# A change to a kernel

A Trainium2 kernel in raw Bass. Each change is traced through the code before it is run; then its result is given, and at the end why.

## The inputs

From the reference program:

~~~python
D_MODEL = 1024
BATCH = 1
SEQ = 256
DEPTH = 1
HEAD_DIM = 64
DIFF_WIDTH = D_MODEL // 2
DIFF_V_DIM = 2 * HEAD_DIM
N_DIFF_HEADS = DIFF_WIDTH // DIFF_V_DIM
MOBA_WIDTH = D_MODEL - DIFF_WIDTH
N_MOBA_HEADS = MOBA_WIDTH // HEAD_DIM
MIX_WIDTH = DIFF_WIDTH + MOBA_WIDTH
DQ_COLS = N_DIFF_HEADS * 2 * HEAD_DIM
DK_COLS = N_DIFF_HEADS * 2 * HEAD_DIM
DV_COLS = N_DIFF_HEADS * DIFF_V_DIM
MQ_COLS = N_MOBA_HEADS * HEAD_DIM
MK_COLS = N_MOBA_HEADS * HEAD_DIM
MV_COLS = N_MOBA_HEADS * HEAD_DIM
IN_WIDTH = DQ_COLS + DK_COLS + DV_COLS + MQ_COLS + MK_COLS + MV_COLS
Q_BLOCK = 128
MOBA_Q_BLOCK = 64
MOBA_BLOCK = 256
MOBA_TOPK = 3
N_BUCKETS = 32
MAX_DISTANCE = 128
N_BIAS_HEADS = N_DIFF_HEADS + N_MOBA_HEADS
N_GROUPS = 4
EXPERTS_PER_GROUP = 8
N_EXPERTS = N_GROUPS * EXPERTS_PER_GROUP
EXPERT_TOPK = 2
EXPERT_FF = D_MODEL // 2
EPS = 1e-6
NEG = -1e30
kernel_name = "hymba_diff_moba_hmoe_block"
_drawn_inputs = setup_inputs
def setup_inputs(seed: int = 0) -> dict:
    key = jax.random.key(seed)
    ks = jax.random.split(key, 24)
    f32 = jnp.float32
    nrm = lambda k, shape, s: jax.random.normal(k, shape, f32) * s
    gain = lambda k, shape: 1.0 + 0.05 * jax.random.normal(k, shape, f32)
    d = D_MODEL
    return {
        "x": nrm(ks[0], (BATCH, SEQ, d), 1.0),
        "c": nrm(ks[1], (BATCH, d), 1.0),
        "w_ada": nrm(ks[2], (DEPTH, d, 6 * d), 0.5 * d ** -0.5),
        "b_ada": nrm(ks[3], (DEPTH, 6 * d), 0.01),
        "pre_mix_gain": gain(ks[4], (DEPTH, d)),
        "post_mix_gain": gain(ks[5], (DEPTH, d)),
        "pre_ffn_gain": gain(ks[6], (DEPTH, d)),
        "post_ffn_gain": gain(ks[7], (DEPTH, d)),
        "w_in": nrm(ks[8], (DEPTH, d, IN_WIDTH), d ** -0.5),
        "lambda_q1": nrm(ks[9], (DEPTH, HEAD_DIM), 0.1),
        "lambda_k1": nrm(ks[10], (DEPTH, HEAD_DIM), 0.1),
        "lambda_q2": nrm(ks[11], (DEPTH, HEAD_DIM), 0.1),
        "lambda_k2": nrm(ks[12], (DEPTH, HEAD_DIM), 0.1),
        "diff_head_gain": gain(ks[13], (DEPTH, DIFF_V_DIM)),
        "w_out": nrm(ks[14], (DEPTH, MIX_WIDTH, d), MIX_WIDTH ** -0.5),
        "rel_bias": nrm(ks[15], (N_BUCKETS, N_BIAS_HEADS), 0.5),
        "w_group": nrm(ks[16], (DEPTH, d, N_GROUPS), d ** -0.5),
        "b_group": nrm(ks[17], (DEPTH, N_GROUPS), 0.01),
        "w_expert": nrm(ks[18], (DEPTH, d, N_EXPERTS), d ** -0.5),
        "b_expert": nrm(ks[19], (DEPTH, N_EXPERTS), 0.01),
        "w_gate": nrm(ks[20], (DEPTH, N_EXPERTS, d, EXPERT_FF), d ** -0.5),
        "w_up": nrm(ks[21], (DEPTH, N_EXPERTS, d, EXPERT_FF), d ** -0.5),
        "w_down": nrm(ks[22], (DEPTH, N_EXPERTS, EXPERT_FF, d), EXPERT_FF ** -0.5),
    }
def setup_inputs(seed=0):
    import zlib
    import numpy as np
    out = dict(_drawn_inputs(seed))
    spreads = {}
    factors = {'post_ffn_gain': 4.15,
     'lambda_q1': 8.0,
     'lambda_k1': 2.767,
     'b_group': 3.262,
     'b_expert': 2.959}
    for name, (base, spread) in spreads.items():
        noise = np.random.default_rng([zlib.crc32(name.encode()), seed]).standard_normal(out[name].shape)
        drawn = base * np.exp(spread * noise) if base else spread * noise
        out[name] = jnp.asarray(drawn.astype(out[name].dtype))
    for name, factor in factors.items():
        out[name] = (out[name] * factor).astype(out[name].dtype)
    return out
~~~

## The kernel

This version passes the check below. Parts that the changes do not touch are left out, as marked.

~~~python
import math
from contextlib import ExitStack
import concourse.bass as bass
from concourse import mybir
P = 128
SEQ, D = 256, 1024
TT = SEQ // P
DC = D // P
HEAD = 64
N_DIFF, N_MOBA = 4, 8
N_BIAS = N_DIFF + N_MOBA
PAIRS = N_DIFF + N_MOBA // 2
N_BUCKETS, MAX_DISTANCE = 32, 128
N_GROUPS, PER_GROUP = 4, 8
N_EXPERTS = N_GROUPS * PER_GROUP
FF = D // 2
FC = FF // P
EPS, NEG = 1e-6, -1e30
LAMBDA_INIT = 0.8 - 0.6 * math.exp(-0.3 * 0)
UW = 2048
RING = 12
AHEAD = 2
UPE = 6
SPLITS = 4
SLOTS = 64
PASSES = SEQ // SLOTS
def prologue_units():
    units = [("ada", 0, k) for k in range(DC)]
    ada2 = [("ada", a, k) for a in (1, 2) for k in range(DC)]
    for b in range(6):
        units += [("win", b, 0), ("win", b, 1)]
        n = 3 if b < 4 else 2
        units += ada2[:n]
        ada2 = ada2[n:]
    return units + [("wout", u, 0) for u in range(4)]
UNITS = prologue_units()
BASE = len(UNITS)
UNIT_AT = {u: n for n, u in enumerate(UNITS)}
def on_tensor(unit):
    return unit[0] == "ada" and unit[1] == 0 and unit[2] % 2 == 1
ADA_ORDER = [u for u in UNITS if u[0] == "ada" and not on_tensor(u)]
FIRST_ADA = DC // 2
def slot_of(n):
    return n % RING
def uses_of(n):
    return n // RING + 1
def buckets():
    exact = N_BUCKETS // 2
    def bucket(d):
        if d < exact:
            return d
        return min(exact + int(math.log(d / exact) / math.log(MAX_DISTANCE / exact) * (N_BUCKETS - exact)),
                   N_BUCKETS - 1)
# ... lines 54 to 60 left out
def build(nc, x, c, w_ada, b_ada, pre_mix_gain, post_mix_gain, pre_ffn_gain, post_ffn_gain, w_in,
# ... lines 62 to 64 left out
    ALU, ACT, AX = mybir.AluOpType, mybir.ActivationFunctionType, mybir.AxisListType
    ctx = ExitStack()
    with ctx:
        def sb(name, shape, dt=f32, at=ctx):
            return at.enter_context(nc.sbuf_tensor(name, shape, dt))
        def sem(name):
            return ctx.enter_context(nc.semaphore(name))
        W, WL = [], []
        for slot in range(RING):
            with nc.sbuf_tensor(f"W{slot}", [P, UW], f32) as w:
                W.append(w)
            WL.append(sb(f"WL{slot}", [P, UW], f32r))
        X = sb("X", [P, TT, D])
        Hn = sb("Hn", [P, TT, D])
        G2 = sb("G2", [P, D])
# ... lines 80 to 83 left out
        before = sb("before", [P, P])
# ... lines 85 to 88 left out
        st = sb("st", [P, 64])
# ... lines 90 to 93 left out
        LE = N_EXPERTS + 1
        PG = sb("PG", [P, LE, 2, TT])
# ... lines 96 to 103 left out
        S = sb("S", [P, 2, 2, 3 * P], at=early)
        PT = sb("PT", [P, 2, 3 * P], at=early)
# ... lines 106 to 111 left out
        MOD = sb("MOD", [P, 6 * D], at=early)
# ... lines 113 to 115 left out
        sq = MOD[:, 0:D]
        diag = MOD[:, D:2 * D].rearrange("p (n q) -> p n q", n=N_DIFF * TT)
        WH = sb("WH", [P, SPLITS, UW], f32r)
        H3 = sb("H3", [P, 3, TT, D], bf16)
        GU = sb("GU", [P, 2 * FF])
        XT = sb("XT", [P, DC, 2, SLOTS], f32r)
        SG = sb("SG", [P, FC * SLOTS])
        HID = sb("HID", [P, FC, SLOTS])
        HT = sb("HT", [P, FC, 2, SLOTS], f32r)
        YH = sb("YH", [P, D], f32r)
        YL = sb("YL", [P, D], f32r)
        OH = sb("OH", [P, 2, TT, 2 * SLOTS], bf16)
        OG = sb("OG", [P, 2, TT, 2 * SLOTS])
        ST = sb("ST", [P, 2, SEQ], f32r)
        gcol = sb("gcol", [P, 2])
        junk = W[0][:, 0:D]
        PS = ctx.enter_context(nc.psum_tensor("PS", [P, 8, 512], f32))
        OUT = PS[:, 0:4, :].rearrange("p (t n) f -> p t (n f)", t=TT)
        ACC = PS[:, 4:8, :].rearrange("p (t n) f -> p t (n f)", t=TT)
        line_dram = nc.dram_tensor("line_dram", [N_BIAS, 3 * P], f32).ap()
# ... lines 136 to 142 left out
        stat_sq, stat_std, stat_inv = sem("stat_sq"), sem("stat_std"), sem("stat_inv")
        h_ready, hT_mm, hT_ready = sem("h_ready"), sem("hT_mm"), sem("hT_ready")
# ... lines 145 to 149 left out
        out_mm, x2_ready, logit_mm, dve_step = (sem(n) for n in ("out_mm", "x2_ready", "logit_mm", "dve_step"))
# ... lines 151 to 160 left out
        cur_ready, pass_shift, final_row, stored = sem("cur_ready"), sem("pass_shift"), sem("final_row"), sem("stored")
        gained, warm = sem("gained"), sem("warm")
        block = ctx.enter_context(nc.Block())
        def projection_bank(b, half):
            return 2 * (b % 2) + half if b < 3 else half
        def value_bank(g):
            return 6 + g % 2 if g < N_DIFF else 6
        def output_chunk(g):
            return g if g < N_DIFF else 4 + g
        def by_pairs(eng, pair):
            pair(0)
            with eng.Fori(1, N_EXPERTS // 2) as i:
                pair(i)
        def all_passes(eng, one_pass):
            one_pass(0)
            most = eng.value_load(maxcnt[0:1, 0:1], min_val=0, max_val=SEQ)
            for p in range(1, PASSES):
                with eng.If(most > SLOTS * p):
                    one_pass(p)
        def experts_before(i, odd, p):
            return i * 2 + (odd + N_EXPERTS * p)
        def units_before(i, odd, p, u):
            return i * (2 * UPE) + (UPE * odd + u + N_EXPERTS * UPE * p)
        def turn_in_pass(i, odd):
            return odd if isinstance(i, int) else 2
        def ahead(i, odd, u, p):
            return isinstance(i, int) and odd == 0 and u < SPLITS and p == 0
        def ring_slot(odd, u):
            return slot_of(BASE + UPE * odd + u)
        def unit_source(e, u):
            if u < 4:
                w = (w_gate, w_up)[u // 2]
                v = w.rearrange("l e (h k p) f -> h (l e) p k f", p=P, h=2)[u % 2]
            else:
                v = w_down.rearrange("l e (h k p) f -> h (l e) p k f", p=P, h=2)[u - 4]
            return v[bass.ds(e, 1)].rearrange("a p k f -> p (a k) f")
        @block.sync
        def _(sp):
            def load(n, source):
                k = source.shape[1]
                sp.dma_start(W[slot_of(n)][:].rearrange("p (k f) -> p k f", k=k), source).then_inc(unit_in[slot_of(n)], 16)
            def wait_reader(n):
                kind, a, b = UNITS[n]
                if on_tensor(UNITS[n]):
                    sp.wait_ge(ada_mm, b // 2 + 1)
                elif kind == "ada":
                    sp.wait_ge(ada_used, ADA_ORDER.index(UNITS[n]) + 1)
                elif kind == "win":
                    sp.wait_ge(win_used, 2 * (a + 1))
                else:
                    sp.wait_ge(out_mm, TT)
            for n, (kind, a, b) in enumerate(UNITS):
                if n >= RING:
                    wait_reader(n - RING)
                elif n >= AHEAD:
                    sp.wait_ge(unit_in[n - AHEAD], 16)
                if kind == "ada":
                    load(n, w_ada[0, b * P:(b + 1) * P, a * UW:(a + 1) * UW].rearrange("p (k f) -> p k f", k=1))
                elif kind == "win":
                    load(n, w_in[0].rearrange("(h k p) n -> h p k n", h=2, p=P)[b][:, :, a * 512:(a + 1) * 512])
                else:
                    load(n, w_out[0].rearrange("(h k p) n -> h p k n", h=4, p=P)[a])
            def stream(p):
                first = 32 * p * UPE
                for u in range(2 * UPE):
                    if p == 0:
                        wait_reader(BASE + u - RING)
                    else:
                        sp.wait_ge(split_used, first + u + 1 - RING)
                    load(BASE + first + u, unit_source(u // UPE, u % UPE))
                with sp.Fori(1, N_EXPERTS // 2) as i:
                    for u in range(2 * UPE):
                        sp.wait_ge(split_used, i * (2 * UPE) + (first + u + 1 - RING))
                        load(BASE + u, unit_source(i * 2 + u // UPE, u % UPE))
            stream(0)
            sp.wait_ge(placed, 1)
            most = sp.value_load(maxcnt[0:1, 0:1], min_val=0, max_val=SEQ)
            for p in range(1, PASSES):
                with sp.If(most > SLOTS * p):
                    stream(p)
            out_v = out[0].rearrange("(t p) d -> p t d", p=P)
            for part in range(2 * TT):
                t, cols = part // 2, slice(part % 2 * 512, part % 2 * 512 + 512)
                sp.wait_ge(final_row, part + 1)
                sp.dma_start(out_v[:, t, cols], Hn[:, t, cols]).then_inc(stored, 16)
            sp.wait_ge(stored, 16 * 2 * TT)
        @block.gpsimd
        def _(pool):
# ... lines 249 to 259 left out
            nc.gpsimd.iota(num32[:], pattern=[[0, TT], [1, N_EXPERTS]], base=-64, channel_multiplier=0,
                           allow_small_or_imprecise_dtypes=True).then_inc(consts, 1)
            nc.gpsimd.memset(MOD[:, 2 * D:], 0.0).then_inc(rest_zero, 1)
            nc.gpsimd.memset(line[:], NEG).then_inc(pool_step, 1)
            pool.wait_ge(pool_step, 2)
            pool.wait_ge(tab_in, 16)
            spread = buckets()
            for lo, hi, b in spread:
                nc.gpsimd.tensor_scalar(line[:, 255 - hi:256 - lo], ones[0:N_BIAS, 0:1].to_broadcast([N_BIAS, hi - lo + 1]),
                                        tabT[:, b:b + 1], None, ALU.mult).then_inc(table_set, 1)
            pool.wait_ge(table_set, len(spread))
            pool.dma_start(line_dram, line[:]).then_inc(line_out, 16)
# ... lines 272 to 275 left out
            nc.gpsimd.tensor_copy(ident16[:], ident[:]).then_inc(consts, 1)
            nc.gpsimd.tensor_tensor(stack2[:], ident[:, 0:SLOTS], ident[:, SLOTS:P], ALU.add).then_inc(consts, 1)
            pool.wait_ge(inv_rms, 1)
            n = N_DIFF * TT
            nc.gpsimd.tensor_tensor(diag, ident[:].rearrange("p (o q) -> p o q", o=1).to_broadcast([P, n, P]),
                                    st[:, 56:56 + n].rearrange("p (n o) -> p n o", o=1).to_broadcast([P, n, P]),
                                    ALU.mult).then_inc(diag_ready, 1)
            pool.wait_ge(gain_in, 48)
            pool.wait_ge(mod_row, 2)
            nc.gpsimd.tensor_tensor(MOD[:, 2 * D:3 * D], MOD[:, 2 * D:3 * D], gain[:, 1, :], ALU.mult).then_inc(gained, 1)
            pool.wait_ge(mod_row, 4)
            nc.gpsimd.tensor_tensor(MOD[:, 4 * D:5 * D], MOD[:, 4 * D:5 * D], gain[:, 2, :], ALU.mult).then_inc(gained, 1)
            pool.wait_ge(mod_row, 5)
            nc.gpsimd.tensor_tensor(G2[:], G2[:], MOD[:, 5 * D:], ALU.mult).then_inc(gained, 1)
            def column(e, buf):
                nc.gpsimd.tensor_copy(cur[:, buf, :, :], PG[:, bass.ds(e, 1), :, :].rearrange("p e a t -> p (e a) t")).then_inc(cur_ready, 1)
            def prepare(e, buf, m, n):
                pool.wait_ge(cur_ready, m)
                if not isinstance(n, int) or n:
                    pool.wait_ge(onehot_ready, n * (2 * TT))
                column(e + 1, 1 - buf)
                for t in range(TT):
                    nc.gpsimd.tensor_scalar(OH[:, buf, t, :], slot_no[:], cur[:, buf, 0, t:t + 1], None,
                                            ALU.is_equal).then_inc(onehot_ready, 1)
                for t in range(TT):
                    nc.gpsimd.tensor_scalar(OG[:, buf, t, :], slot_no[:], cur[:, buf, 0, t:t + 1],
                                            cur[:, buf, 1, t:t + 1], ALU.is_equal, ALU.mult).then_inc(onehot_ready, 1)
            def one_pass(p):
                at = (N_EXPERTS + 1) * p
# ... lines 305 to 320 left out
        def _(act):
            def broadcast(row, n):
                return bass.AP(row.tensor, row.offset, [[0, P], [1, n]])
            with nc.allow_non_contiguous_dma(reason="small columns"):
                act.dma_start(cT[:], c.rearrange("b (k p) -> p (b k)", p=P)).then_inc(c_in, 16)
                act.dma_start(tabT[:], rel_bias.rearrange("b h -> h b")).then_inc(tab_in, 16)
                act.wait_ge(mod_zero, 1)
                act.dma_start(MOD[0:1, 0:2 * D], b_ada[:, 0:2 * D]).then_inc(ada_b_in, 16)
                act.dma_start(X[:], x[0].rearrange("(t p) d -> p t d", p=P)).then_inc(x_in, 16)
                act.dma_start(gain[:, 0, :], broadcast(pre_mix_gain, D)).then_inc(pre_gain_in, 16)
                act.wait_ge(c_in, 16)
                nc.scalar.activation(cS[:], cT[:], ACT.Silu).then_inc(c_silu, 1)
                act.wait_ge(rest_zero, 1)
                act.dma_start(MOD[0:1, 2 * D:], b_ada[:, 2 * D:]).then_inc(ada_b_rest, 16)
            def root_mean(n, source, squares):
                nc.scalar.activation(squares, source, ACT.Square, accum_out=st[:, n:n + 1]).then_inc(stat_sq, 1)
                act.wait_ge(stat_sq, n + 1)
                nc.scalar.activation(st[:, n:n + 1], st[:, n:n + 1], ACT.Sqrt, bias=epsb[:], scale=1.0 / D).then_inc(stat_std, 1)
            act.wait_ge(x_in, 16)
            act.wait_ge(consts, 1)
            for t in range(TT):
                root_mean(t, X[:, t, :], Hn[:, t, :])
            act.wait_ge(ada_mm, DC // 2)
            nc.scalar.copy(MOD[:, 0:D], PS[:, 0:2, :].rearrange("p b f -> p (b f)")).then_inc(mod_row, 1)
            def bias_matrix(b):
                act.wait_ge(toe_mm, b + 1)
                nc.scalar.copy(toe[:, 2 * b:2 * b + 2, :], PS[:, 4 + b % 4, :].rearrange("p (h j) -> p h j", h=2)).then_inc(toe_ready, 1)
# ... lines 348 to 353 left out
            def projection(half):
                b, h = half // 2, half % 2
                act.wait_ge(win_used, half + 1)
                bank = PS[:, projection_bank(b, h), :]
                if b in (2, 5):
                    nc.scalar.copy(Hn[:, h, (b // 3) * 512:(b // 3) * 512 + 512], bank).then_inc(proj_ready, 1)
                else:
                    chunk = {0: 0, 1: 4, 3: 8, 4: 12}[b] + 2 * h
                    nc.scalar.mul(qkT[:, chunk:chunk + 2, :], bank.rearrange("p (s t) -> p s t", t=SEQ),
                                  HEAD ** -0.5 if b in (0, 3) else 1.0).then_inc(proj_ready, 1)
            def exps(g):
                act.wait_ge(negmax, 2 * (g + 1))
                for m in range(2):
                    for t, cols in ((0, slice(0, P)), (1, slice(P, 3 * P))):
                        col = 16 + 8 * (g % 2) + 2 * t + m
                        nc.scalar.activation(S[:, g % 2, m, cols], S[:, g % 2, m, cols], ACT.Exp,
                                             bias=st[:, col:col + 1],
                                             accum_out=st[:, col + 4:col + 5]).then_inc(exp_ready, 1)
            def transposed(g):
                act.wait_ge(pt_mm, g + 1)
                if g:
                    act.wait_ge(pv_mm, g)
                maps = 1 if g < N_DIFF else 2
                nc.scalar.copy(PT[:, 0:maps, :], PS[:, 4:4 + maps, 0:3 * P]).then_inc(pt_ready, 1)
            def outputs(g):
                act.wait_ge(pv_mm, g + 1)
                y = PS[:, value_bank(g), 0:SEQ]
                nc.scalar.copy(qkT[:, output_chunk(g), :], y).then_inc(y_ready, 1)
                if g < N_DIFF:
                    nc.scalar.activation(sq[:, g * SEQ:(g + 1) * SEQ], y, ACT.Square).then_inc(y_ready, 1)
            with nc.allow_non_contiguous_dma(reason="small columns"):
                for n, row in enumerate((lambda_q1, lambda_q2, lambda_k1, lambda_k2)):
# ... lines 386 to 388 left out
                act.dma_start(gain[:, 2, :], broadcast(pre_ffn_gain, D)).then_inc(gain_in, 16)
                act.dma_start(G2[:], broadcast(post_ffn_gain, D)).then_inc(gain_in, 16)
                act.dma_start(wr[:, :, 0:N_GROUPS], w_group[0].rearrange("(k p) n -> p k n", p=P)).then_inc(router_in, 16)
                act.dma_start(wr[:, :, N_GROUPS:], w_expert[0].rearrange("(k p) n -> p k n", p=P)).then_inc(router_in, 16)
# ... lines 393 to 402 left out
            act.wait_ge(lam_sum, 1)
            nc.scalar.activation(st[:, 10:12], st[:, 8:10], ACT.Exp).then_inc(lam_exp, 1)
            exps(0)
            for j in range(6):
# ... lines 407 to 415 left out
            for g in range(N_DIFF, PAIRS):
                transposed(g)
                if g == 4:
                    exps(5)
                if g + 2 < PAIRS:
                    exps(g + 2)
                if g == 4:
                    act.wait_ge(sq_mm, 1)
                    nc.scalar.activation(st[:, 56:64], PS[:, 7, 0:N_DIFF * TT], ACT.Sqrt, bias=epsb[:],
                                         scale=1.0 / (2 * HEAD)).then_inc(rms_ready, 1)
                part = g - 2
                act.wait_ge(mod_mm, part - 1)
                into = MOD[:, part * D:(part + 1) * D]
                if part == 4:
                    nc.scalar.activation(into, PS[:, 0:2, :].rearrange("p b f -> p (b f)"), ACT.Identity,
                                         bias=ones[:, 0:1]).then_inc(mod_row, 1)
                else:
                    nc.scalar.copy(into, PS[:, 0:2, :].rearrange("p b f -> p (b f)")).then_inc(mod_row, 1)
                outputs(g)
            nc.scalar.activation(st[:, 14:15], epsb[:], ACT.Sqrt).then_inc(warm, 1)
            act.wait_ge(pv_mm, PAIRS)
            act.wait_ge(gained, 3)
            for u in range(SPLITS):
                act.wait_ge(unit_in[ring_slot(0, u)], 16 * uses_of(BASE + u))
                nc.scalar.copy(WH[:, u, :], W[ring_slot(0, u)][:]).then_inc(hi_ready, 1)
            def h2_transposed(t):
                for g in (2 * t, 2 * t + 1):
                    act.wait_ge(hT_mm, 4 + g + 1)
                    nc.scalar.copy(hT[:, 4 * (g % 2):4 * (g % 2) + 4, t * P:(t + 1) * P],
                                   PS[:, 4 + g, :].rearrange("p (k t) -> p k t", k=4)).then_inc(hT_ready, 1)
            for t in range(TT):
                act.wait_ge(out_mm, t + 1)
                root_mean(2 + 2 * t, OUT[:, t, :], Hn[:, t, :])
                if t:
                    h2_transposed(0)
                act.wait_ge(x2_ready, t + 1)
                root_mean(3 + 2 * t, X[:, t, :], Hn[:, t, :])
            h2_transposed(1)
            for part in range(2):
                for t in range(TT):
                    if part:
                        act.wait_ge(rest_ready, t + 1)
                    nc.scalar.copy(H3[:, part, t, :], Hn[:, t, :]).then_inc(part_ready, 1)
            act.wait_ge(group_sub, 1)
            nc.scalar.activation(rt[:, 0, :, 0:N_GROUPS], rt[:, 0, :, 0:N_GROUPS], ACT.Exp).then_inc(group_exp, 1)
            act.wait_ge(pair_sub, 1)
            nc.scalar.activation(st[:, 44:46], st[:, 44:46], ACT.Exp).then_inc(pair_exp, 1)
            act.wait_ge(pos_mm, 1)
            def one_pass(p):
                def split_high(i, odd, u):
                    if ahead(i, odd, u, p):
                        return
                    n = units_before(i, odd, p, u)
                    ready = 16 * uses_of(BASE + UPE * odd + u) + 16 * (N_EXPERTS // 2) * p
                    act.wait_ge(unit_in[ring_slot(odd, u)], i * 16 + ready)
                    if turn_in_pass(i, odd) or u >= SPLITS or p:
                        act.wait_ge(split_used, n + (1 - SPLITS))
                    nc.scalar.copy(WH[:, (UPE * odd + u) % SPLITS, :], W[ring_slot(odd, u)][:]).then_inc(hi_ready, 1)
                def output_high(buf, units):
                    act.wait_ge(split_used, units)
                    nc.scalar.mul(YH[:], PS[:, 2:4, :].rearrange("p b f -> p (b f)"),
                                  gcol[:, buf:buf + 1]).then_inc(yh_ready, 1)
                def tokens(n):
                    act.wait_ge(gather_mm, n + 1)
                    nc.scalar.copy(XT[:, :, 0, :], PS[:, 2, :].rearrange("p (k s) -> p k s", k=DC)).then_inc(xh_ready, 1)
                def gate_up(n):
                    act.wait_ge(split_used, n * UPE + 4)
                    nc.scalar.copy(GU[:], PS[:, 0:2, :].rearrange("p b f -> p (b f)")).then_inc(gu_read, 1)
                def silu(n):
                    act.wait_ge(gt_mm, n + 1)
                    nc.scalar.activation(SG[:], PS[:, 0, 0:FC * SLOTS], ACT.Silu).then_inc(silu_ready, 1)
                def slots(n, buf, used):
                    act.wait_ge(prep_mm, n + 1)
                    if used:
                        act.wait_ge(scat_mm, n - 1)
                    nc.scalar.copy(ST[:, buf, :], PS[:, 1, :].bitcast(bf16)[:, 0:SEQ]).then_inc(scatT_ready, 1)
                    nc.scalar.copy(gcol[:, buf:buf + 1], PS[:, 1, SEQ:SEQ + 1]).then_inc(scatT_ready, 1)
# ... lines 493 to 512 left out
                silu(end - 1)
                nc.scalar.activation(st[:, 14:15], epsb[:], ACT.Sqrt).then_inc(warm, 1)
                output_high(1, UPE * end)
                act.wait_ge(scat_mm, end)
# ... lines 517 to 521 left out
        def _(dve):
            steps = [0]
            def link(ins):
                steps[0] += 1
                ins.then_inc(dve_step, 1)
                dve.wait_ge(dve_step, steps[0])
            def ada(n):
                _, a, k = ADA_ORDER[n]
                at = UNIT_AT[ADA_ORDER[n]]
                dve.wait_ge(unit_in[slot_of(at)], 16 * uses_of(at))
                if n:
                    dve.wait_ge(ada_used, n)
                m = MOD[:, a * UW:(a + 1) * UW]
                nc.vector.scalar_tensor_tensor(m, W[slot_of(at)][:, :], cS[:, k:k + 1], m,
                                               ALU.mult, ALU.add).then_inc(ada_used, 1)
            nc.vector.memset(MOD[:, 0:2 * D], 0.0).then_inc(mod_zero, 1)
            dve.wait_ge(c_silu, 1)
            nc.vector.tensor_copy(cSb, cS[:].rearrange("p (k two) -> p k two", two=2)[:, :, 1:2].to_broadcast([P, DC // 2, P])).then_inc(cs_ready, 1)
# ... lines 540 to 542 left out
            def inverse(n):
                dve.wait_ge(stat_std, n + 1)
                nc.vector.reciprocal(st[:, 48 + n:49 + n], st[:, n:n + 1]).then_inc(stat_inv, 1)
            def modulate(t, scale, shift, n):
                dve.wait_ge(stat_inv, n + 1)
                link(nc.vector.scalar_tensor_tensor(Hn[:, t, :], X[:, t, :], st[:, 48 + n:49 + n], scale, ALU.mult, ALU.mult))
                nc.vector.tensor_tensor(Hn[:, t, :], Hn[:, t, :], shift, ALU.add).then_inc(h_ready, 1)
            inverse(0)
            inverse(1)
# ... lines 552 to 562 left out
            link(nc.vector.tensor_tensor(lams[:, 0:2, :], lams[:, 0:2, :], lams[:, 2:4, :], ALU.mult))
            nc.vector.tensor_reduce(st[:, 8:10], lams[:, 0:2, :], AX.X, ALU.add).then_inc(lam_sum, 1)
            dve.wait_ge(lam_exp, 1)
            link(nc.vector.tensor_tensor(st[:, 12:13], st[:, 11:12], st[:, 10:11], ALU.subtract))
# ... lines 567 to 570 left out
            def scores(g):
# ... lines 572 to 575 left out
                for t, cols, j in ((0, slice(0, P), slice(P, 2 * P)), (1, slice(P, 3 * P), slice(0, 2 * P))):
                    if g < N_DIFF:
                        bias = toe[:, g:g + 1, j].to_broadcast([P, 2, j.stop - j.start])
                    else:
                        h = N_DIFF + 2 * (g - N_DIFF)
                        bias = toe[:, h:h + 2, j]
                    nc.vector.tensor_tensor(S[:, g % 2, :, cols], PS[:, 2:4, cols], bias, ALU.add).then_inc(score_read, 1)
                for t, cols in ((0, slice(0, P)), (1, slice(P, 3 * P))):
                    dve.wait_ge(score_read, 2 * g + 1 + t)
                    nc.vector.tensor_reduce(st[:, s0 + 2 * t:s0 + 2 * t + 2], S[:, g % 2, :, cols], AX.X, ALU.max,
                                            negate=True).then_inc(negmax, 1)
            def probabilities(g):
# ... lines 588 to 591 left out
                if g < N_DIFF:
                    for t in range(2):
                        link(nc.vector.tensor_tensor(st[:, 40 + t:41 + t], st[:, inv + 2 * t + 1:inv + 2 * t + 2], st[:, 13:14], ALU.mult))
                for t, cols in ((0, slice(0, P)), (1, slice(P, 3 * P))):
                    for m in range(2):
                        e = S[:, g % 2, m, cols]
                        r = st[:, inv + 2 * t + m:inv + 2 * t + m + 1]
                        if g < N_DIFF and m == 1:
                            r = st[:, 40 + t:41 + t]
                        ins = nc.vector.tensor_scalar(e, e, r, None, ALU.mult)
                        if g >= N_DIFF:
                            ins.then_inc(prob_ready, 1)
                        elif m == 1:
                            link(ins)
                    if g < N_DIFF:
                        nc.vector.tensor_tensor(S[:, g % 2, 0, cols], S[:, g % 2, 0, cols], S[:, g % 2, 1, cols],
                                                ALU.add).then_inc(prob_ready, 2)
            scores(0)
            ada(FIRST_ADA + 9)
            probabilities(0)
            for g in range(1, 5):
                if g == 1:
                    ada(FIRST_ADA + 10)
                scores(g)
                ada(FIRST_ADA + 10 + g)
                probabilities(g)
            scores(5)
            ada(FIRST_ADA + 15)
            scores(6)
            probabilities(5)
            dve.wait_ge(rms_ready, 1)
            nc.vector.reciprocal(st[:, 56:64], st[:, 56:64]).then_inc(inv_rms, 1)
            def scale_diff(half):
                dve.wait_ge(rms_mm, half + 1)
                yd = qkT[:, 2 * half:2 * half + 2, :].rearrange("p h t -> p (h t)")
                nc.vector.scalar_tensor_tensor(yd, yd, hgain[:], PS[:, 7, :], ALU.mult, ALU.mult).then_inc(ydiff_ready, 1)
            scores(7)
            probabilities(6)
            scale_diff(0)
            probabilities(7)
            scale_diff(1)
            for u in range(SPLITS):
                dve.wait_ge(hi_ready, u + 1)
                nc.vector.tensor_tensor(WL[ring_slot(0, u)][:], W[ring_slot(0, u)][:], WH[:, u, :].bitcast(f32),
                                        ALU.subtract).then_inc(lo_ready, 1)
            dve.wait_ge(gained, 3)
            for t in range(TT):
                n = 2 + 2 * t
                inverse(n)
                dve.wait_ge(stat_inv, n + 1)
                link(nc.vector.scalar_tensor_tensor(Hn[:, t, :], OUT[:, t, :], st[:, 48 + n:49 + n], MOD[:, 2 * D:3 * D],
                                                    ALU.mult, ALU.mult))
                nc.vector.tensor_tensor(X[:, t, :], X[:, t, :], Hn[:, t, :], ALU.add).then_inc(x2_ready, 1)
                inverse(n + 1)
                modulate(t, MOD[:, 4 * D:5 * D], MOD[:, 3 * D:4 * D], n + 1)
            nc.vector.memset(GU[:, 0:256], 0.0).then_inc(zero_ready, 1)
            for t in range(TT):
                dve.wait_ge(hT_mm, 4 + 2 * (t + 1))
                dve.wait_ge(part_ready, t + 1)
                nc.vector.tensor_tensor(Hn[:, t, :], Hn[:, t, :], H3[:, 0, t, :], ALU.subtract).then_inc(rest_ready, 1)
            R = [rt[:, k, :, :] for k in range(10)]
            L = logits[:]
            G, E = L[:, :, 0:N_GROUPS], L[:, :, N_GROUPS:]
            g4 = lambda k: rt[:, k, :, 0:N_GROUPS]
            def spread(v, n):
                return v.rearrange("p (t o) -> p t o", o=1).to_broadcast([P, TT, n])
            def first_of(vals, most, k, n):
                a, b = rt[:, k, :, 0:n], rt[:, k + 1, :, 0:n]
                link(nc.vector.tensor_tensor(a, vals, spread(most, n), ALU.is_equal))
                link(nc.vector.tensor_tensor(b, a, num32[:, :, 0:n], ALU.mult))
                link(nc.vector.tensor_reduce(st[:, 46:48], b, AX.X, ALU.min))
                link(nc.vector.tensor_tensor(a, num32[:, :, 0:n], spread(st[:, 46:48], n), ALU.is_equal))
                return a
            dve.wait_ge(logit_mm, 1)
            link(nc.vector.tensor_copy(L, PS[:, 0, 0:TT * 36].rearrange("p (t n) -> p t n", t=TT)))
            gm, gw, m1, m2, d, t1 = (st[:, a:a + 2] for a in (32, 34, 36, 38, 44, 40))
            link(nc.vector.tensor_reduce(gm, G, AX.X, ALU.max))
            nc.vector.tensor_tensor(g4(0), G, spread(gm, N_GROUPS), ALU.subtract).then_inc(group_sub, 1)
            gsel = first_of(G, gm, 1, N_GROUPS)
            link(nc.vector.tensor_scalar(g4(3), gsel, -1.0, -NEG, ALU.add, ALU.mult))
            link(nc.vector.tensor_tensor(R[4].rearrange("p t (g j) -> p t g j", g=N_GROUPS),
                                         E.rearrange("p t (g j) -> p t g j", g=N_GROUPS),
                                         g4(3).rearrange("p t (g o) -> p t g o", o=1).to_broadcast([P, TT, N_GROUPS, PER_GROUP]),
                                         ALU.add))
            link(nc.vector.tensor_reduce(m1, R[4], AX.X, ALU.max))
            o1 = first_of(R[4], m1, 5, N_EXPERTS)
            link(nc.vector.scalar_tensor_tensor(R[7], o1, 3.0 * NEG, R[4], ALU.mult, ALU.add))
            link(nc.vector.tensor_reduce(m2, R[7], AX.X, ALU.max))
            nc.vector.tensor_tensor(d, m2, m1, ALU.subtract).then_inc(pair_sub, 1)
            o2 = first_of(R[7], m2, 8, N_EXPERTS)
            dve.wait_ge(group_exp, 1)
            nc.vector.tensor_tensor(R[2], o1, o2, ALU.add).then_inc(routed, 1)
            link(nc.vector.tensor_reduce(gw, g4(0), AX.X, ALU.add))
            link(nc.vector.reciprocal(gw, gw))
            dve.wait_ge(pair_exp, 1)
            link(nc.vector.tensor_scalar(t1, d, 1.0, None, ALU.add))
            link(nc.vector.reciprocal(t1, t1))
            link(nc.vector.tensor_tensor(t1, t1, gw, ALU.mult))
            link(nc.vector.tensor_tensor(d, d, t1, ALU.mult))
            link(nc.vector.tensor_tensor(R[6], o1, spread(t1, N_EXPERTS), ALU.mult))
            link(nc.vector.tensor_tensor(R[9], o2, spread(d, N_EXPERTS), ALU.mult))
# ... lines 693 to 701 left out
            for t in range(TT):
                dve.wait_ge(part_ready, TT + t + 1)
                nc.vector.tensor_tensor(H3[:, 2, t, :], Hn[:, t, :], H3[:, 1, t, :], ALU.subtract).then_inc(h3_ready, 1)
            def one_pass(p):
                if p:
                    dve.wait_ge(onehot_ready, 2 * TT * N_EXPERTS * p)
                    nc.vector.tensor_scalar(PG[:, :, 0, :], PG[:, :, 0, :], -float(SLOTS), None, ALU.add).then_inc(pass_shift, 1)
                def split_low(i, odd, u):
                    if ahead(i, odd, u, p):
                        return
                    n = units_before(i, odd, p, u)
                    dve.wait_ge(hi_ready, n + 1)
                    nc.vector.tensor_tensor(WL[ring_slot(odd, u)][:], W[ring_slot(odd, u)][:],
                                            WH[:, (UPE * odd + u) % SPLITS, :].bitcast(f32), ALU.subtract).then_inc(lo_ready, 1)
                def output_low(buf, done):
                    dve.wait_ge(yh_ready, done)
                    nc.vector.scalar_tensor_tensor(YL[:], PS[:, 2:4, :].rearrange("p b f -> p (b f)"), gcol[:, buf:buf + 1],
                                                   YH[:].bitcast(f32), ALU.mult, ALU.subtract).then_inc(yl_ready, 1)
                def tokens_low(n):
                    dve.wait_ge(xh_ready, n + 1)
                    nc.vector.tensor_tensor(XT[:, :, 1, :], PS[:, 2, :].rearrange("p (k s) -> p k s", k=DC),
                                            XT[:, :, 0, :].bitcast(f32), ALU.subtract).then_inc(xt_ready, 1)
                def hidden(n):
                    whole = HID[:].rearrange("p k s -> p (k s)")
                    dve.wait_ge(silu_ready, n + 1)
                    nc.vector.tensor_tensor(HT[:, :, 0, :], SG[:].rearrange("p (k s) -> p k s", k=FC),
                                            PS[:, 0, FC * SLOTS:].rearrange("p (k s) -> p k s", k=FC), ALU.mult).then_inc(hid_step, 1)
                    nc.vector.tensor_tensor(whole, SG[:], PS[:, 0, FC * SLOTS:], ALU.mult).then_inc(hid_step, 1)
                    dve.wait_ge(hid_step, n * 2 + 2)
                    nc.vector.tensor_tensor(HT[:, :, 1, :], HID[:], HT[:, :, 0, :].bitcast(f32), ALU.subtract).then_inc(hid_ready, 1)
                def pair(i):
                    for odd in (0, 1):
                        n = experts_before(i, odd, p)
                        turn = turn_in_pass(i, odd)
                        tokens_low(n)
                        if turn:
                            hidden(n - 1)
                        for u in (0, 1, 2):
                            split_low(i, odd, u)
                        if turn:
                            output_low(1 - odd, n)
                        for u in (3, 4, 5):
                            split_low(i, odd, u)
                by_pairs(dve, pair)
                hidden(N_EXPERTS * (p + 1) - 1)
                output_low(1, N_EXPERTS * (p + 1))
                dve.wait_ge(scat_mm, N_EXPERTS * (p + 1))
            all_passes(dve, one_pass)
            for t in range(TT):
                inverse(6 + t)
                dve.wait_ge(stat_inv, 7 + t)
                for half in range(2):
                    cols = slice(half * 512, half * 512 + 512)
                    link(nc.vector.scalar_tensor_tensor(Hn[:, t, cols], ACC[:, t, cols], st[:, 54 + t:55 + t], G2[:, cols],
                                                        ALU.mult, ALU.mult))
                    nc.vector.tensor_tensor(Hn[:, t, cols], Hn[:, t, cols], X[:, t, cols], ALU.add).then_inc(final_row, 1)
        @block.tensor
        def _(pe):
            def arrived(unit):
                at = UNIT_AT[unit]
                pe.wait_ge(unit_in[slot_of(at)], 16 * uses_of(at))
            pe.wait_ge(consts, 6)
            def sum_rows(parts, first_bank):
                for b, part in enumerate(parts):
                    last = nc.tensor.matmul(PS[:, first_bank + b, :], ones[:], part, start=True, stop=True)
                last.then_inc(mod_mm, 1)
            def mod_parts(a):
                return [MOD[:, a * D + 512 * b:a * D + 512 * b + 512] for b in range(2)]
            pe.wait_ge(cs_ready, 1)
            for i in range(DC // 2):
                if i == DC // 2 - 1:
                    pe.wait_ge(ada_used, FIRST_ADA)
                    for b, part in enumerate(mod_parts(0) + mod_parts(1)):
                        nc.tensor.matmul(PS[:, b, :], ones[:], part, start=False, stop=False)
                arrived(("ada", 0, 2 * i + 1))
                for b in range(4):
                    last = nc.tensor.matmul(PS[:, b, :], cSb[:, i, :], W[slot_of(UNIT_AT["ada", 0, 2 * i + 1])][:, b * 512:(b + 1) * 512],
                                            start=(i == 0), stop=(i == DC // 2 - 1))
                last.then_inc(ada_mm, 1)
            def transpose_h(t, before_h, bank):
                pe.wait_ge(h_ready, before_h + t + 1)
                for half in range(2):
                    for k in range(4):
                        last = nc.tensor.transpose(PS[:, bank + 2 * t + half, k * P:(k + 1) * P],
                                                   Hn[:, t, (4 * half + k) * P:(4 * half + k + 1) * P], ident[:])
                    last.then_inc(hT_mm, 1)
            def flip_bias(b):
                if b == 0:
                    pe.wait_ge(toe_in, 16)
                nc.tensor.matmul(PS[:, 4 + b % 4, :], flip[:], toe[:, 2 * b:2 * b + 2, :].rearrange("p h j -> p (h j)"),
                                 start=True, stop=True).then_inc(toe_mm, 1)
# ... lines 793 to 831 left out
            def transpose_probabilities(g):
                pe.wait_ge(prob_ready, 4 * (g + 1))
                if g:
                    pe.wait_ge(pt_ready, g)
                for m in range(1 if g < N_DIFF else 2):
                    for n in range(3):
                        last = nc.tensor.transpose(PS[:, 4 + m, n * P:(n + 1) * P], S[:, g % 2, m, n * P:(n + 1) * P], ident[:])
                last.then_inc(pt_mm, 1)
# ... lines 840 to 859 left out
            def sum_part(a):
                pe.wait_ge(ada_used, FIRST_ADA + DC * (a // 2))
                if a == 2:
                    pe.wait_ge(proj_ready, 12)
                else:
                    pe.wait_ge(mod_row, a - 1)
                sum_rows(mod_parts(a), 0)
            def spread_inverse(half):
                if half == 0:
                    pe.wait_ge(diag_ready, 1)
                else:
                    pe.wait_ge(ydiff_ready, half)
                nc.tensor.matmul(PS[:, 7, :], ones[:], diag[:, 4 * half:4 * half + 4, :].rearrange("p n q -> p (n q)"),
                                 start=True, stop=True).then_inc(rms_mm, 1)
# ... lines 874 to 912 left out
            def project_out(t, rows, begin, end):
                for k in rows:
                    arrived(("wout", k // 2, 0))
                    for half in range(2):
                        wo = W[slot_of(UNIT_AT["wout", k // 2, 0])][:, (k % 2) * D + half * 512:(k % 2) * D + half * 512 + 512]
                        last = nc.tensor.matmul(PS[:, 2 * t + half, :], qkT[:, output_chunk(k), t * P:(t + 1) * P], wo,
                                                start=(begin and k == rows[0]), stop=(end and k == rows[-1]))
                if end:
                    last.then_inc(out_mm, 1)
            pe.wait_ge(ydiff_ready, 2)
            pe.wait_ge(score_read, 2 * PAIRS)
# ... lines 924 to 944 left out
            E = N_EXPERTS
# ... lines 946 to 953 left out
                def gather(n, buf, turn):
                    pe.wait_ge(onehot_ready, n * (2 * TT) + TT)
                    if turn == 2 or p:
                        pe.wait_ge(yl_ready, n - 1)
                    for k in range(DC):
                        for t in range(TT):
                            for part in range(3):
                                last = nc.tensor.matmul(PS[:, 2, k * SLOTS:(k + 1) * SLOTS], H3[:, part, t, k * P:(k + 1) * P],
                                                        OH[:, buf, t, 0:SLOTS], start=(t == 0 and part == 0),
                                                        stop=(t == TT - 1 and part == 2))
                    last.then_inc(gather_mm, 1)
                def transpose_gate_up(n):
                    pe.wait_ge(gu_read, n + 1)
                    for q in range(2 * FC):
                        last = nc.tensor.matmul(PS[:, 0, q * SLOTS:(q + 1) * SLOTS], GU[:, q * P:(q + 1) * P], stack2[:],
                                                start=True, stop=True)
                    last.then_inc(gt_mm, 1)
                def prepare(n, buf):
                    pe.wait_ge(onehot_ready, (n + 1) * (2 * TT))
                    for t in range(TT):
                        nc.tensor.transpose(PS[:, 1, :].bitcast(bf16)[:, t * P:(t + 1) * P], OH[:, buf, t, :], ident16[:])
                    for t in range(TT):
                        last = nc.tensor.matmul(PS[:, 1, SEQ:SEQ + 1], OG[:, buf, t, :], ones[:, 0:1],
                                                start=(t == 0), stop=(t == TT - 1))
                    last.then_inc(prep_mm, 1)
                def scatter(n, buf):
                    for y, ready in ((YH, yh_ready), (YL, yl_ready)):
                        pe.wait_ge(ready, n + 1)
                        for t in range(TT):
                            for half in range(2):
                                last = nc.tensor.matmul(PS[:, 4 + 2 * t + half, :], ST[:, buf, t * P:(t + 1) * P],
                                                        y[:, half * 512:half * 512 + 512],
                                                        start=False, stop=True, skip_group_check=True)
                    last.then_inc(scat_mm, 1)
                def unit(n, at, outs):
                    for high in (True, False):
                        pe.wait_ge(hi_ready if high else lo_ready, n + 1)
                        w = WH[:, at % SPLITS, :] if high else WL[ring_slot(0, at)][:]
                        for q in range(4):
                            bank, lhsT, begin, end = outs(q, high)
                            last = nc.tensor.matmul(PS[:, bank, :], lhsT, w[:, q * 512:(q + 1) * 512],
                                                    start=begin, stop=end)
                    last.then_inc(split_used, 1)
                def gate_up(n, odd):
                    pe.wait_ge(xt_ready, n + 1)
                    pe.wait_ge(scatT_ready, n * 2 + 2)
                    for u in range(4):
                        def into(q, high):
                            k = 4 * (u % 2) + q
                            return (u // 2, XT[:, k, :, :].rearrange("p a s -> p (a s)"),
                                    k == 0 and high, k == DC - 1 and not high)
                        unit(n * UPE + u, UPE * odd + u, into)
                def down(n, odd):
                    pe.wait_ge(hid_ready, n + 1)
                    for u in (4, 5):
                        def into(q, high):
                            k = 2 * (u - 4) + q // 2
                            return (2 + q % 2, HT[:, k, :, :].rearrange("p a s -> p (a s)"),
                                    k == 0 and high, k == FC - 1 and not high)
                        unit(n * UPE + u, UPE * odd + u, into)
# ... lines 1014 to 1034 left out
_INS = ["x", "c", "w_ada", "b_ada", "pre_mix_gain", "post_mix_gain", "pre_ffn_gain", "post_ffn_gain", "w_in",
        "lambda_q1", "lambda_k1", "lambda_q2", "lambda_k2", "diff_head_gain", "w_out", "rel_bias",
        "w_group", "b_group", "w_expert", "b_expert", "w_gate", "w_up", "w_down"]
_OUT = ((1, 256, 1024), "float32")
def kernel(**inputs):
# ... lines 1040 to 1045 left out
    for name in _INS:
        a = _np.ascontiguousarray(inputs[name])
        arrays[f"in_{name}_dram"] = a
        args.append(nc.dram_tensor(f"in_{name}_dram", a.shape, _mybir.dt.from_np(a.dtype), kind="ExternalInput").ap())
    args.append(nc.dram_tensor("out_0_dram", _OUT[0], _mybir.dt.from_np(_np.dtype(_OUT[1])), kind="ExternalOutput").ap())
# ... lines 1051 to 1054 left out
~~~

## The check

Each version is built for the chip and then run in the instruction-level simulator with its race detector on. The run must end, and the outputs must be finite and agree with the reference within bounds. A version can fail by a data race, a semaphore race, a deadlock, NaN or inf, wrong values, a read of memory that it has not written, or a refusal by the build. The simulator fills memory that was never written with NaN and refuses most reads of bytes that still belong to an earlier tile. The race detector takes semaphore waits and drains, with what follows from them, as order. Queue order serves between TensorE's matmuls and transposes, except in the row-tile case below; on another engine it does not order a compute instruction's write after an earlier compute instruction's read, whatever the distance. It also counts as data races, when nothing orders them, two engines on one PSUM bank and 32-partition quadrant, reads included; two matmuls from different row tiles of one tiling mode into one bank and quadrant; and two Pool instructions in which different Q7 cores both read or both write the same 16 partitions, the cores being counted from each operand's start partition. A wait on an engine's compute instruction covers its earlier compute instructions. Most reads of SBUF or PSUM bytes last written under another tensor's name are refused, padding included.

## Change 1, to the kernel above

~~~diff
--- before.py
+++ after.py
@@ -445,11 +445,11 @@
                                    PS[:, 4 + g, :].rearrange("p (k t) -> p k t", k=4)).then_inc(hT_ready, 1)
             for t in range(TT):
                 act.wait_ge(out_mm, t + 1)
-                root_mean(2 + 2 * t, OUT[:, t, :], Hn[:, t, :])
+                root_mean(2 + 2 * t, OUT[:, t, :], sq)
                 if t:
                     h2_transposed(0)
                 act.wait_ge(x2_ready, t + 1)
-                root_mean(3 + 2 * t, X[:, t, :], Hn[:, t, :])
+                root_mean(3 + 2 * t, X[:, t, :], sq)
             h2_transposed(1)
             for part in range(2):
                 for t in range(TT):
@@ -637,13 +637,18 @@
             dve.wait_ge(gained, 3)
             for t in range(TT):
                 n = 2 + 2 * t
+                dve.wait_ge(out_mm, t + 1)
+                link(nc.vector.tensor_tensor(Hn[:, t, :], OUT[:, t, :], MOD[:, 2 * D:3 * D], ALU.mult))
                 inverse(n)
                 dve.wait_ge(stat_inv, n + 1)
-                link(nc.vector.scalar_tensor_tensor(Hn[:, t, :], OUT[:, t, :], st[:, 48 + n:49 + n], MOD[:, 2 * D:3 * D],
-                                                    ALU.mult, ALU.mult))
-                nc.vector.tensor_tensor(X[:, t, :], X[:, t, :], Hn[:, t, :], ALU.add).then_inc(x2_ready, 1)
+                nc.vector.scalar_tensor_tensor(X[:, t, :], Hn[:, t, :], st[:, 48 + n:49 + n], X[:, t, :],
+                                               ALU.mult, ALU.add).then_inc(x2_ready, 1)
+                dve.wait_ge(x2_ready, t + 1)
+                link(nc.vector.tensor_tensor(Hn[:, t, :], X[:, t, :], MOD[:, 4 * D:5 * D], ALU.mult))
                 inverse(n + 1)
-                modulate(t, MOD[:, 4 * D:5 * D], MOD[:, 3 * D:4 * D], n + 1)
+                dve.wait_ge(stat_inv, n + 2)
+                nc.vector.scalar_tensor_tensor(Hn[:, t, :], Hn[:, t, :], st[:, 49 + n:50 + n], MOD[:, 3 * D:4 * D],
+                                               ALU.mult, ALU.add).then_inc(h_ready, 1)
             nc.vector.memset(GU[:, 0:256], 0.0).then_inc(zero_ready, 1)
             for t in range(TT):
                 dve.wait_ge(hT_mm, 4 + 2 * (t + 1))
@@ -748,13 +753,13 @@
                 dve.wait_ge(scat_mm, N_EXPERTS * (p + 1))
             all_passes(dve, one_pass)
             for t in range(TT):
+                link(nc.vector.tensor_tensor(Hn[:, t, :], ACC[:, t, :], G2[:], ALU.mult))
                 inverse(6 + t)
                 dve.wait_ge(stat_inv, 7 + t)
                 for half in range(2):
                     cols = slice(half * 512, half * 512 + 512)
-                    link(nc.vector.scalar_tensor_tensor(Hn[:, t, cols], ACC[:, t, cols], st[:, 54 + t:55 + t], G2[:, cols],
-                                                        ALU.mult, ALU.mult))
-                    nc.vector.tensor_tensor(Hn[:, t, cols], Hn[:, t, cols], X[:, t, cols], ALU.add).then_inc(final_row, 1)
+                    nc.vector.scalar_tensor_tensor(Hn[:, t, cols], Hn[:, t, cols], st[:, 54 + t:55 + t], X[:, t, cols],
+                                                   ALU.mult, ALU.add).then_inc(final_row, 1)
         @block.tensor
         def _(pe):
             def arrived(unit):
~~~

### Trace

1. The diff, hunk by hunk.
 - Hunk 1 (scalar engine): the four `root_mean` calls of the post-mix stage send their squares to `sq`, which is `MOD[:, 0:D]`, and no longer to `Hn[:, t, :]`. They read `OUT[:, t, :]` (PSUM banks 2t and 2t+1) and `X[:, t, :]`. Semaphores: `stat_sq`, `stat_std`.
 - Hunk 2 (vector engine): for each t there is a new `wait_ge(out_mm, t + 1)` and a product `OUT * MOD[2D:3D]` into `Hn`, placed before `inverse(n)`. One scalar_tensor_tensor then forms X. A product `X * MOD[4D:5D]` into `Hn` precedes `inverse(n + 1)`, and a scalar_tensor_tensor raises `h_ready`. Columns used are `st` 48+n and 49+n.
 - Hunk 3 (vector engine): `ACC[:, t, :] * G2` into `Hn` moves ahead of `inverse(6 + t)`. Each half then takes one scalar_tensor_tensor that raises `final_row`.

2. Arithmetic. The old X was `X + (OUT * inv) * gate`; the new one is `X + (OUT * gate) * inv`. The same reordering applies to the modulation and to the final row. Sums of squares still come from unscaled `OUT` and `X`, so the values agree up to rounding.

3. Semaphore counts. For t = 0, n = 2: `inverse(2)` waits `stat_std` 3 and raises `stat_inv` to 3, and the next wait is 3. `inverse(3)` waits 4 and raises `stat_inv` to 4; the wait `n + 2` is 4 and the column read is 49 + 2 = 51, which `inverse(3)` wrote as 48 + 3. For t = 1, n = 4: the waits are 5 and 6, with columns 52 and 53. `x2_ready` and `h_ready` each rise once per t, as before. `link` counts in Python, so fewer or more links cannot desynchronise `dve_step`. In hunk 3, `final_row` still rises four times.

4. Is there a cycle? The vector engine's new `out_mm` wait depends on TensorE's output projection, which the scalar engine also waits for. The vector engine then waits `stat_std`, raised by `root_mean(2)`, which needs only `out_mm` 1 and `stat_sq`. The scalar engine's wait on `x2_ready` 1 comes after that. No new edge runs back, so no deadlock appears.

5. Hazards on `Hn` and `X`. The first product into `Hn[:, t, :]` is linked. The X update reads it and raises `x2_ready`; `dve.wait_ge(x2_ready, t + 1)` closes both the write of X and the read of `Hn` before the second product. That product is linked before the final in-place form. The scalar engine reads X for `root_mean(3)` after `x2_ready`, and the next vector write goes to `Hn`, which the scalar engine no longer touches there. The redirection to `sq` is what makes the early `Hn` write possible. The earlier contents of `Hn`, the value projections, feed TensorE work that precedes the matmuls that raise `out_mm` on its queue, so `out_mm` covers it.

6. The redirected `sq`. Its earlier use was the squares in `outputs(g)` for g < 4, read before `sq_mm`, on which the scalar engine waits when g == 4. Successive squares are separated by the `stat_sq` wait inside `root_mean`. MOD is allocated under `early`; whether its first columns share bytes with `WH`, which is already written here, depends on left-out lines 113 to 115 and others. That is left unsettled.

7. Operand rules. Each new vector instruction takes at most one PSUM tensor: `OUT` against `MOD`, and `ACC` against `G2`. The other new instructions are SBUF only. The two-bank view of `OUT` is the one the replaced instruction read. The SBUF inputs start at partition 0. Nothing here calls for a refusal.

8. Who reads `OUT[:, 0, :]`, and when? On the scalar engine, `act.wait_ge(out_mm, t + 1)` is followed by `root_mean(2, OUT[:, 0, :], sq)`, a Square over banks 0 and 1, all 128 partitions. On the vector engine, `dve.wait_ge(out_mm, t + 1)` is followed by `tensor_tensor(Hn[:, 0, :], OUT[:, 0, :], ...)`, over the same banks and partitions. Both are released by the same value, `out_mm` = 1.

9. Does an earlier wait order the two? Before its read the vector engine waits for `hi_ready` up to 4 and `gained` 3. The `hi_ready` waits cover scalar-engine copies that precede the Square, not the Square itself. On the scalar side, the copies wait on `unit_in`, `pv_mm` and `gained`, then `out_mm`; nothing waits for the vector engine's new product. In the old code the vector read came after `inverse(n)`, whose `stat_std` wait covers the Sqrt, which itself waits `stat_sq` of the Square. That chain ordered the two PSUM reads. The new product sits above `inverse(n)`, so the chain now arrives after the read.

10. Does a read against a read matter? The Trainium skill's PSUM page says that ScalarE and VectorE on one bank and quadrant at once raise `PSUM_COLLISION`, with reads against reads included. The check counts the same thing as a data race. The pair in step 8 is such a pair in all four quadrants of banks 0 and 1.

11. Trip t = 1. The scalar engine reaches `root_mean(4)` on banks 2 and 3 after `root_mean(3)` and `h2_transposed(0)`. The vector engine reaches its product on those banks after `inverse(3)` and the `h_ready` instruction. Both wait `out_mm` 2, and the first later link from scalar to vector is `stat_std` 5, after the vector read. The pair is unordered again.

12. Hunk 3. The vector engine's `ACC` product now precedes the `stat_std` wait of `inverse(6 + t)`. The scalar engine's matching row statistic is in left-out lines 517 to 521; if it reads `ACC` after `scat_mm`, the same clash recurs on banks 4 to 7. The verdict does not need it.

13. Weighing. Counts, arithmetic and the SBUF reuse of `Hn` hold. The certain fault is the first one met: scalar and vector reads of banks 0 and 1, both released by `out_mm` 1 with no order between them. A possible overlap of `sq` with `WH` is unproven, and it could be met no earlier than that Square. The forecast is a data race in the form of a PSUM bank conflict.

Verdict before the run: it fails with a data race (chance of passing: 3 in 100).

### Result

The version failed with a data race.

~~~text
PsumBankConflict: PSUM bank conflict (core 0): Activation READ(PS) and the earlier DVE READ(PS) both use PSUM bank 0, partitions 0-31, and nothing orders them: the earlier instruction is DVE instruction #130 and engine Activation is only synchronized with DVE instructions through #125.
Prior Instruction I-2132 : DVE TensorTensor wait:S[out_mm]>=1 out=[dt.float32@Hn_set:[[2048, 128], [1, 1024]]] in=[dt.float32@PS_set:[[4096, 128], [1, 1024]], dt.float32@MOD_set+2048:[[6144, 128], [1, 1024]]] op=AluOpType.mult  update:S[dve_step]++1
Current Instruction I-1110 : ACT Activation wait:S[out_mm]>=1 out=[dt.float32@MOD_set:[[6144, 128], [1, 1024]], dt.float32@st_set+2:[[64, 128], [1, 1]]] in=[dt.float32@PS_set:[[4096, 128], [1, 1024]], 0, 1, 0] func=ActivationFunctionType.Square  update:S[stat_sq]++1
~~~

## Trying a fix

Steps 8 to 10 found this. DVE #130 is the OUT product released by out_mm 1; Activation I-1110 is the Square, synchronized only through DVE #125. A stat_sq wait before the product supplies the order. Steps 11 and 12 name the same slip for t = 1 and, likely, ACC.

~~~diff
--- before.py
+++ after.py
@@ -638,5 +638,5 @@
             for t in range(TT):
                 n = 2 + 2 * t
-                dve.wait_ge(out_mm, t + 1)
+                dve.wait_ge(stat_sq, n + 1)
                 link(nc.vector.tensor_tensor(Hn[:, t, :], OUT[:, t, :], MOD[:, 2 * D:3 * D], ALU.mult))
                 inverse(n)
@@ -754,4 +754,5 @@
             all_passes(dve, one_pass)
             for t in range(TT):
+                dve.wait_ge(stat_sq, 7 + t)
                 link(nc.vector.tensor_tensor(Hn[:, t, :], ACC[:, t, :], G2[:], ALU.mult))
                 inverse(6 + t)
~~~

Square n raises stat_sq to n + 1, so waits for 3 and 5 put each OUT product after the Square and, through it, after out_mm. The products stay ahead of the inverses. Counts 7 and 8 before ACC rest on left-out lines that likely call root_mean(6 + t). No wait closes a cycle. The remaining risk is that sq shares bytes with WH, which is already written and still needed; that would show as a race or a refused read. Chance of passing: 80 in 100.

The patched version passed the check.

The run confirms that the `stat_sq` waits cure the fault, and the check has no objection to `sq` lying where it does; the patched version was not run on a chip. The products stay ahead of the inverses, but each Square and its product no longer overlap. The `ACC` wait, placed by a guess at left-out lines, was not tested alone. A Square that waits for the product would order the pair too.

## Why change 1 failed

The deciding rule is in the check as stated and on the Trainium skill's PSUM page: two engines that access one bank and 32-partition quadrant with no order between them can collide, reads against reads included. Before the change, the `stat_std` wait inside `inverse(n)` kept the two readers apart, since the Sqrt behind it waits for the Square. A chip is exposed too: by that page, overlapping reads raise `PSUM_COLLISION` and mostly return wrong data.

The trace in hindsight. The forecast was right, by the right cause; steps 8 to 10 decided it and hold. One detail of step 11 is false: for t = 1 the scalar engine runs `root_mean(4)` before `h2_transposed(0)`, since `if t: h2_transposed(0)` stands after it. The pair on banks 2 and 3 is unordered all the same. Step 12 rested on left-out lines: the patched version orders that read with a `stat_sq` wait, but no run shows the second clash itself.

To carry over. When a PSUM read is hoisted above a wait, check whether that wait was also what kept it apart from another engine's access, read or write, to the same bank and quadrant; waiting for the producing matmul alone does not separate readers on two engines.
